# A change to a kernel

A Trainium2 kernel in Tile for eight cores. Each change is traced through the code before it is run; then its result is given, and at the end why.

## The inputs

From the reference program:

~~~python
D_MODEL = 1024
BATCH = 1
SEQ = 512
DEPTH = 1
PLE_DIM = 256
N_HEADS = 8
HEAD_DIM = 64
N_KV_HEADS = 2
HEADS_PER_GROUP = N_HEADS // N_KV_HEADS
L_CMP = 32
D_STRIDE = 16
CMP_HIDDEN = 256
L_SLC = 64
N_SEL = 16
WINDOW = 512
Q_BLOCK = 128
N_BUCKETS = 32
MAX_EXACT = N_BUCKETS // 2
MAX_DISTANCE = 128
D_CONV = D_MODEL // 2
CONV_WIDTH = 31
D_FF = 2816
FFN_CONV_WIDTH = 3
EPS = 1e-6
NEG = -1e30
FORCE = 1e4
N_CONV_IN = 2 * D_CONV
N_Q = N_HEADS * HEAD_DIM
N_KV = 6 * N_KV_HEADS * HEAD_DIM
N_NSA_GATE = 3 * N_HEADS
N_MERGE = 2 * D_MODEL
N_IN = N_CONV_IN + N_Q + N_KV + N_NSA_GATE + N_MERGE
kernel_name = "hybrid_conformer_nsa_gated_block"
_first_inputs = setup_float32
_narrow_inputs = setup_float32
~~~

## The kernel

This version passes the check below. Parts that the changes do not touch are left out, as marked.

~~~python
import numpy as np
import ml_dtypes
from concourse import mybir
import concourse.bass as bass
BF = mybir.dt.bfloat16
F32 = mybir.dt.float32
FR = mybir.dt.float32r
ALU = mybir.AluOpType
ACTF = mybir.ActivationFunctionType
AX = mybir.AxisListType
GROUPS = [list(range(8))]
W8 = ("core_a", "core_b", "hbm")
W4 = ("core_b", "hbm")
EPS = 1e-6
def input_shard_spec():
    return {
        "p": (None, None, W8, None),
        "rel_bias": (None, W8),
        "conv_dw_w": (None, None, W8),
        "conv_dw_b": (None, W8),
        "conv_ln_g": (None, W8),
        "conv_ln_b": (None, W8),
# ... lines 23 to 41 left out
def kernel(tc, ins, outs):
# ... lines 43 to 54 left out
    c_gm = nc.inline_tensor(gm)
    MULT, ADD, SUB, MAX, POW = ALU.mult, ALU.add, ALU.subtract, ALU.max, ALU.pow
    V, A, P, T, S = nc.vector, nc.scalar, nc.gpsimd, nc.tensor, nc.sync
    def stt(out, in0, s, in1, op0, op1, eng=None, **kw):
        return (eng or V).scalar_tensor_tensor(out=out, in0=in0, scalar=s, in1=in1, op0=op0, op1=op1, **kw)
    def ts(out, in0, s1, s2=None, op0=MULT, op1=None, eng=None):
        if s2 is None:
            return (eng or V).tensor_scalar(out=out, in0=in0, scalar1=s1, scalar2=None, op0=op0)
        else:
            return (eng or V).tensor_scalar(out=out, in0=in0, scalar1=s1, scalar2=s2, op0=op0, op1=op1)
    def tt(out, in0, in1, op, eng=None):
        return (eng or V).tensor_tensor(out=out, in0=in0, in1=in1, op=op)
    with tc.sbuf_pool(name="sb", bufs=1) as pool, \
            tc.tile_pool(name="ps", bufs=1, space=bass.MemoryType.PSUM) as psp, \
            tc.tile_pool(name="dr", bufs=1, space=bass.MemoryType.DRAM) as drp:
        def sb(shape, dt, name, tag=None):
            return pool.tile(shape, dt, name=name, tag=tag or name)
        def pg(shape, dt, name):
            return psp.tile(shape, dt, name=name, tag="g", bufs=7)
        wps = psp.tile([128, 512], F32, name="wps", tag="w", bufs=1)
        def warm(lhs, rhs, n):
            for _ in range(n):
                T.matmul(wps[0:lhs.shape[1], 0:rhs.shape[1]], lhs, rhs, start=True, stop=True)
        def gate(dma, inst):
            tc.add_manual_dep(dma.ins, inst.ins.name, mybir.DependencyInfo(mybir.DependencyClass.Sync, mybir.DependencyReason.DATA), reason="pace bulk loads")
        def send(sem, dst, src, pattern):
            kw = {"repeat": pattern} if "S" not in pattern.split("->")[0] else {"rearrange": pattern}
            n = cc.remote_dma_broadcast_einops(dst, src, remote_sem=cc.sems[sem], **kw)
            cc.wait_inc(cc.sems[sem], n, acquire=[dst])
        AG, A2A = "R p f -> S p R f", "R p S f -> S p R f"
        mats = sb([128, 448], BF, "mats")
        eye = mats[:, 0:128]
        eye2 = mats[:, 128:192]
        rev = mats[:, 320:448]
# ... lines 89 to 92 left out
        st3 = sb([32, 2, 64], BF, "st3")
        st4 = sb([8, 384], BF, "st4")
        hot = sb([33, 1040], BF, "hot")
        relc = sb([33, 1], BF, "relc")
        gmt = sb([128, 2], F32, "gmt")
        order = tc.manual_schedule()
        order.__enter__()
# ... lines 100 to 102 left out
        A.dma_start(out=mats[:], in_=c_mat[:, :])
        A.dma_start(out=st1[:], in_=ins["norm_mix"][0].rearrange("(k p) -> k p", p=128))
        nc.scalar.preload_act_table_set("exp_and_others")
        for i in range(2):
            S.dma_start(out=xr[:, i, :], in_=x[0, 128 * i:128 * i + 128, :])
        S.dma_start(out=relc[0:32, :], in_=ins["rel_bias"][:, :])
        S.dma_start(out=hot[:], in_=c_hot[:, :])
        for i in range(2, 4):
            S.dma_start(out=xr[:, i, :], in_=x[0, 128 * i:128 * i + 128, :])
        warm(wz[:, 0:128], wz[:], 7)
        pid = nc.partition_id()
        gid = pid // 4
        o64 = gid * 64
        wi = ins["w_in"][0].rearrange("(k p) c -> p k c", p=128)
        zp_cm = tc.sbuf_pool(name="zp", bufs=1)
        zp = zp_cm.__enter__()
        def zt(shape, dt, name, tag=None):
            return zp.tile(shape, dt, name=name, tag=tag or name)
        r_kk = zt([128, 8, 2, 64], BF, "r_kk")
        r_q = zt([128, 8, 68], BF, "r_q")
        r_v = zt([128, 8, 2, 64], BF, "r_v")
        r_a = zt([128, 8, 2, 64], BF, "r_a")
        r_u = zt([128, 8, 2, 64], BF, "r_u")
        r_m = zt([128, 8, 256], BF, "r_m")
        r_c1 = zt([128, 32, 64], BF, "r_c1")
        r_c2 = zt([64, 2, 64], BF, "r_c2")
        w_kk = zt([128, 8, 2, 64], FR, "w_kk")
        w_q = zt([128, 8, 68], FR, "w_q")
        w_v = zt([128, 8, 2, 64], FR, "w_v")
        w_a = zt([128, 8, 2, 64], FR, "w_a")
        w_u = zt([128, 8, 2, 64], FR, "w_u")
        w_m = zt([128, 8, 256], FR, "w_m")
        wc1 = zt([128, 32, 64], FR, "wc1")
        wc2 = zt([64, 2, 64], FR, "wc2")
        xT = zt([128, 8, 512], FR, "xT")
        blk = zt([128, 32, 32], FR, "blk")
        for j in range(2):
            S.dma_start(out=r_kk[:, :, j, :], in_=wi[:, :, bass.ds(o64 + (1792 + 256 * j), 64)])
        S.dma_start(out=r_q[:, :, 0:64], in_=wi[:, :, bass.ds(pid * 64 + 1024, 64)])
        S.dma_start(out=r_q[:, :, 64:68], in_=wi[:, :, bass.ds(pid * 3 + 2304, 4)])
        for j in range(2):
            S.dma_start(out=r_a[:, :, j, :], in_=wi[:, :, bass.ds(o64 + (1536 + 128 * j), 64)])
        for j in range(2):
            S.dma_start(out=r_v[:, :, j, :], in_=wi[:, :, bass.ds(o64 + (1920 + 256 * j), 64)])
        P.dma_start(out=st2[0:31, :], in_=ins["conv_dw_w"][0])
        P.dma_start(out=st2[31:32, :], in_=ins["conv_dw_b"][:, :])
        P.dma_start(out=st2[32:33, :], in_=ins["conv_ln_g"][:, :])
        P.dma_start(out=st2[33:34, :], in_=ins["conv_ln_b"][:, :])
        P.dma_start(out=brow[:], in_=ins["conv_dw_b"][:, :])
        P.dma_start(out=st3[:, 0, :], in_=ins["cmp_pe_k"][0])
        P.dma_start(out=st3[:, 1, :], in_=ins["cmp_pe_v"][0])
        xo = sb([128, 512], BF, "xo")
        pr = sb([64, 256], BF, "pr")
# ... lines 156 to 159 left out
        gl = sb([128, 512], BF, "gl")
        ones = sb([128, 128], FR, "ones")
        onesf = sb([128, 128], F32, "onesf")
        onesb = sb([1, 128], BF, "onesb")
        mhalf = sb([128, 4], F32, "mhalf")
        A2 = sb([128, 544], BF, "A2")
        rowv = sb([1, 1040], BF, "rowv")
        scr = drp.tile([1, 1040], BF, name="scr")
        tb = sb([128, 912], BF, "tb")
        gcol = sb([128, 8], F32, "gcol")
        ss = sb([128, 4], F32, "ss")
        junk = sb([128, 1024], BF, "junk", tag="shA")
        junk2 = sb([128, 1024], BF, "junk2", tag="shB")
        rst = sb([128, 4], F32, "rst")
        dg = sb([128, 4, 128], FR, "dg")
        eye4 = sb([4, 4], FR, "eye4")
        RB = sb([128, 512], F32, "RB")
        pe = sb([128, 32], F32, "pe")
        cw = sb([128, 34], F32, "cw")
        wv = sb([128, 16], BF, "wv")
        lng = sb([128, 2], F32, "lng")
        D = sb([128, 16, 64], BF, "D")
        kk = sb([128, 512], FR, "kk")
        qq = sb([128, 512], FR, "qq")
        za = sb([128, 512], FR, "za")
        vT = sb([128, 512], BF, "vT")
        vv = sb([128, 4, 128], BF, "vv")
        gT = sb([4, 512], FR, "gT")
        gt = sb([128, 4, 4], F32, "gt")
        hx = sb([64, 2, 32], F32, "hx")
        h2 = sb([64, 2, 32], F32, "h2")
        hg = sb([64, 2, 32], FR, "hg")
        ck = sb([64, 96], FR, "ck")
        cka = sb([64, 8, 96], FR, "cka")
        stl = sb([128, 8], F32, "stl")
        sta = sb([128, 8, 8], F32, "sta")
        gid_e = sb([64, 2, 64], FR, "gid_e")
        kc = sb([64, 32], FR, "kc")
        vc = sb([32, 64], BF, "vc")
        cm = sb([128, 4], F32, "cm")
        csum = sb([128, 4], F32, "csum")
        Pc = sb([128, 4, 32], BF, "Pc")
        rc = sb([128, 4], F32, "rc")
        cmask = sb([128, 1], F32, "cmask")
        PcT = sb([32, 4, 128], BF, "PcT")
        mga = sb([128, 8, 2, 64], BF, "mga")
        sred = sb([128, 8], F32, "sred")
# ... lines 207 to 211 left out
        PR = [sb([128, 2, 128 * i + 128], BF, "PR%d" % i) for i in range(4)]
# ... lines 213 to 216 left out
        dgs = sb([128, 4, 3, 128], BF, "dgs")
# ... lines 218 to 225 left out
        V.memset(mhalf[:], -0.5)
        V.memset(wv[:], 0.0)
        V.memset(blk[:, :, 31:32].bitcast(F32), 0.0)
        V.memset(ck[:].bitcast(F32), 0.0)
        V.memset(st4[:, 352:384], 0.0)
        V.memset(cmask[:], 1.0)
        V.memset(A2[:], 0.0)
        V.tensor_copy(ones[:], onesf[:])
        V.tensor_copy(foldr[:], mats[:, 192:320])
        V.tensor_copy(eye4[:], eye[0:4, 0:4])
        P.affine_select(out=cmask[:], in_=cmask[:], compare_op=ALU.is_ge, fill=0.0, base=-31, pattern=[[0, 1]], channel_multiplier=1)
        def sq(i, eng):
            if eng is A:
                A.activation(junk[:], xr[:, i, :], ACTF.Square, accum_out=ss[:, i:i + 1])
            else:
                stt(junk2[:], xr[:, i, :], 1.0, xr[:, i, :], MULT, MULT, accum_out=ss[:, i:i + 1])
        sq(0, A)
        pt = pg([128, 8], BF, "ptg")
        T.transpose(pt[:], st1[:], eye[0:8, 0:8])
        V.tensor_copy(gcol[:], pt[:])
        def xt(h, k2):
            pt = pg([128, 2, 256], BF, "ptx")
            for j in range(2):
                for i in range(2):
                    T.transpose(pt[:, j, 128 * i:128 * i + 128], xr[:, 2 * h + i, 128 * (2 * k2 + j):128 * (2 * k2 + j) + 128], eye)
            for j in range(2):
                k = 2 * k2 + j
                if j == 0:
                    ts(xT[:, k, 256 * h:256 * h + 256], pt[:, j], gcol[:, k:k + 1])
                else:
                    A.activation(xT[:, k, 256 * h:256 * h + 256], pt[:, j], ACTF.Copy, scale=gcol[:, k:k + 1])
        for k2 in range(4):
            xt(0, k2)
        pbs = []
        for o, n in ((0, 512), (512, 512), (1024, 16)):
            ps = pg([1, 512], F32, "pbias")
            T.matmul(ps[:, 0:n], relc[:], hot[:, o:o + n], start=True, stop=True)
            pbs.append((ps, o, n))
        for b_, (ps, o, n) in enumerate(pbs):
            (A.copy if b_ != 1 else V.tensor_copy)(rowv[:, o:o + n], ps[:, 0:n])
        P.tensor_copy(w_kk[:, 0:4], r_kk[:, 0:4])
        P.dma_start(out=scr[:, :], in_=rowv[:])
        for k2 in range(4):
            xt(1, k2)
        V.tensor_copy(w_kk[:, 4:8], r_kk[:, 4:8])
        sq(1, V)
        sq(2, A)
        sq(3, A)
        P.tensor_copy(w_q[:], r_q[:])
        P.tensor_copy(w_a[:], r_a[:])
        ts(rst[:], ss[:], 1.0 / 1024, EPS, MULT, ADD)
        tt(rst[:], rst[:], mhalf[:], POW, eng=P)
        sf = scr[:, :]
        P.dma_start(out=tb[:], in_=bass.AP(sf.tensor, sf.offset, [[1, 128], [1, 912]]))
        for j in range(2):
            S.dma_start(out=r_u[:, :, j, :], in_=wi[:, :, bass.ds(pid * 64 + 512 * j, 64)])
        S.dma_start(out=r_c1[0:64, :, :], in_=ins["w_ck1"][0].rearrange("(l d) h -> d l h", d=64))
        S.dma_start(out=r_c1[64:128, :, :], in_=ins["w_cv1"][0].rearrange("(l d) h -> d l h", d=64))
        S.dma_start(out=r_c2[:, 0, :], in_=ins["w_ck2"][0])
        S.dma_start(out=r_c2[:, 1, :], in_=ins["w_cv2"][0])
        S.dma_start(out=gmt[:], in_=c_gm[bass.ds(pid, 1), :].broadcast_to([128, 2]))
        P.tensor_copy(w_v[:], r_v[:])
        def zmm(wk, name, m=128):
            ps = pg([128, 512], F32, name)
            for k in range(8):
                T.matmul(ps[0:m, :], wk(k), xT[:, k, :], start=k == 0, stop=k == 7)
            return ps
        def fl(w):
            return lambda k: w[:, k].rearrange("p j c -> p (j c)")
        zkk = zmm(fl(w_kk), "zkk")
        pt = pg([64, 34], BF, "ptc")
        T.transpose(pt[:], st2[:], eye[0:34, 0:34])
        V.tensor_copy(cw[0:64, :], pt[:])
        V.tensor_copy(cw[64:128, :], pt[:])
        ts(wv[0:64, :], cw[0:64, 0:31:2], 0.5)
        ts(wv[64:128, 1:16], cw[64:128, 1:31:2], 0.5)
        ts(lng[:], cw[:, 32:34], 0.5)
        pt = pg([128, 32], BF, "ptp")
        T.transpose(pt[:], st3[:].rearrange("l j d -> l (j d)"), eye[0:32, 0:32])
        V.tensor_copy(pe[:], pt[:])
        zq = pg([128, 512], F32, "zq")
        for k in range(8):
            g_q = T.matmul(zq[0:68, :], w_q[:, k], xT[:, k, :], start=k == 0, stop=k == 7)
        for i in range(4):
            ts(dg[:, i, :], eye, rst[:, i:i + 1])
        zza = pg([128, 512], F32, "zza")
        prb = pg([128, 512], F32, "prb")
        for k in range(8):
            if k == 1:
                for i in range(4):
                    g_w = T.matmul(prb[:, 128 * i:128 * i + 128], ones[:], dg[:, i, :], start=True, stop=True)
            T.matmul(zza[:], fl(w_a)(k), xT[:, k, :], start=k == 0, stop=k == 7)
        A.copy(RB[:], prb[:])
        def bulk(g, out, in_):
            gate(S.dma_start(out=out, in_=in_), g)
        bulk(g_q, out=r_m[:], in_=wi[:, :, bass.ds(pid * 256 + 2328, 256)])
        for b_, nm_ in ((0, "w_conv_out"), (64, "w_attn_out")):
            for q in range(4):
                bulk(g_w, out=wca[b_:b_ + 64, 2 * q:2 * q + 2, :], in_=ins[nm_][0].rearrange("(r p) c -> p r c", p=64)[:, 2 * q:2 * q + 2, :])
        def ld_out(g, q):
            bulk(g, out=wout[:, 2 * q:2 * q + 2, :], in_=ins["w_out"][0].rearrange("(k p) c -> p k c", p=128)[:, 2 * q:2 * q + 2, :])
        ld_out(g_w, 0)
        ld_out(g_w, 1)
        for h in range(2):
            bulk(g_w, out=xo[64 * h:64 * h + 64, :], in_=x[0, bass.ds(pid * 64, 64), 512 * h:512 * h + 512])
        bulk(g_w, out=pr[:], in_=ins["p"][0, 0])
        for nm_, t in (("norm_ffn", gf), ("norm_ple", gp), ("norm_final", gl)):
            src = ins[nm_]
            for h in range(2):
                v = src[0:1, 512 * h:512 * h + 512] if nm_ != "norm_final" else src[512 * h:512 * h + 512].unsqueeze(0)
                bulk(g_w, out=t[64 * h:64 * h + 64, :], in_=v.broadcast_to([64, 512]))
        for gv in range(2):
            bulk(g_w, out=st4[3 * gv:3 * gv + 3, 0:352], in_=ins["ffn_dw_w"][0][:, bass.ds(pid * 352 + 2816 * gv, 352)])
            bulk(g_w, out=st4[6 + gv:7 + gv, 0:352], in_=ins["ffn_dw_b"][:, bass.ds(pid * 352 + 2816 * gv, 352)])
        P.tensor_copy(w_u[:], r_u[:])
        tt(kk[:], zkk[:], RB[:], MULT)
        stt(qq[0:64, :], zq[0:64, :], 0.125, RB[0:64, :], MULT, MULT)
        A.copy(qq[64:128, :], qq[0:64, :])
        tt(gT[:], zq[64:68, :], RB[64:68, :], MULT)
        zzv = zmm(fl(w_v), "zzv")
        P.tensor_copy(wc1[:, 0:16], r_c1[:, 0:16])
        tt(za[:], zza[:], RB[:], MULT)
        zav = za[:].rearrange("p (c l) -> p c l", l=16)
        P.tensor_copy(wc1[:, 16:32], r_c1[:, 16:32])
        for q in range(2):
            tt(blk[:, 16 * q:16 * q + 16, 0:31], zav[:, q:q + 31, :].rearrange("p c l -> p l c"),
               pe[:, 16 * q:16 * q + 16].unsqueeze(2).to_broadcast([128, 16, 31]), ADD, eng=(V, P)[q])
        P.tensor_copy(wc2[:], r_c2[:])
        tt(D[:], eye2.unsqueeze(1).to_broadcast([128, 16, 64]), wv[:].unsqueeze(2).to_broadcast([128, 16, 64]), MULT, eng=P)
        sps = {}
        def scores(i):
            n = 128 * (i + 1)
            sp = [pg([128, 512], F32, "sps%d" % b) for b in range(2)]
            sps[i] = sp
            for b in range(2):
                T.matmul(sp[b][:, 0:n], qq[64 * b:64 * b + 64, 128 * i:128 * i + 128], kk[64 * b:64 * b + 64, 0:n], start=True, stop=False)
            for b in range(2):
                T.matmul(sp[b][:, 0:n], rev, tb[:, 384 - 128 * i:384 - 128 * i + n], start=False, stop=True)
        def softmax(i):
            n = 128 * (i + 1)
            for b in range(2):
                V.tensor_reduce(out=nm[:, i, b:b + 1], in_=sps[i][b][:, 0:n], axis=AX.X, op=MAX, negate=True)
                A.activation(PR[i][:, b, 0:n], sps[i][b][:, 0:n], ACTF.Exp, bias=nm[:, i, b:b + 1], accum_out=sm[:, i, b:b + 1])
        def scales(i):
            V.reciprocal(rs[:, i, :], sm[:, i, :])
            tt(rs[:, i, :], rs[:, i, :], gt[:, i, 1:3], MULT)
            for b in range(2):
                ts(dgs[:, i, b, :], eye, rs[:, i, b:b + 1])
        def transp(i):
            n = 128 * (i + 1)
            pts = PTs[i]
            for b in range(2):
                ps = pg([128, 512], F32, "pPT")
                for j in range(i + 1):
                    T.matmul(ps[:, 128 * j:128 * j + 128], PR[i][:, b, 128 * j:128 * j + 128], dgs[:, i, b, :], start=True, stop=True)
                if b == 0 and i > 1:
                    V.tensor_copy(pts[:, b, 0:n], ps[:, 0:n])
                else:
                    A.copy(pts[:, b, 0:n], ps[:, 0:n])
        def values(i):
            for b in range(2):
                for j in range(i + 1):
                    T.matmul(po[i // 2][64:128, i % 2, :], vv[:, j, 64 * b:64 * b + 64], PTs[i][:, b, 128 * j:128 * j + 128], start=i % 2 == 0 and b == 0 and j == 0, stop=False)
        def mergegate(j, ps=None):
            ps = ps or zmm(lambda k: w_m[:, k, 128 * j:128 * j + 128], "zm%d" % j)
            tmp = sb([128, 512], F32, "mtmp%d" % j, tag="sh" + "CD"[j])
            tt(tmp[:], ps[:], RB[:], MULT)
            A.activation(mgt[:, :, j, :], tmp[:].rearrange("p (s f) -> p s f", s=8), ACTF.Tanh, scale=0.5)
            send(3 + j, mga[:, :, j, :], mgt[:, :, j, :], A2A)
        scores(0)
        softmax(0)
        pgt = pg([128, 4, 4], F32, "pgt")
        for i in range(4):
            T.matmul(pgt[:, i, :], gT[:, 128 * i:128 * i + 128], eye4[:], start=True, stop=True)
        A.activation(gt[:], pgt[:], ACTF.Tanh, scale=0.5)
        zzu = zmm(fl(w_u), "zu")
        tt(vT[:], zzv[:], RB[:], MULT)
        ts(gt[:], gt[:], 0.5, 0.5, MULT, ADD)
        scales(0)
        pvt = pg([128, 4, 128], BF, "pvt")
        for i in range(4):
            T.transpose(pvt[:, i, :], vT[:, 128 * i:128 * i + 128], eye)
        uz = sb([128, 512], F32, "uz", tag="shA")
        tu = sb([64, 512], F32, "tu", tag="shB")
        tt(uz[:], zzu[:], RB[:], MULT)
        A.activation(tu[:], uz[64:128, :], ACTF.Tanh, scale=0.5)
        scores(1)
        softmax(1)
        stt(A2[0:64, 32:544], tu[:], 1.0, uz[0:64, :], ADD, MULT)
        P.tensor_copy(w_m[:, :, 0:128], r_m[:, :, 0:128])
        P.tensor_copy(A2[64:128, 33:544], A2[0:64, 32:543])
        scores(2)
        softmax(2)
        A.copy(vv[:], pvt[:])
        P.tensor_copy(w_m[:, :, 128:256], r_m[:, :, 128:256])
        for j in range(2):
            ts(gid_e[:, j, :], eye[0:64, 0:64], gmt[0:64, j:j + 1], eng=P)
        scales(1)
        ph = [pg([64, 32], F32, "ph%d" % j) for j in range(2)]
        for l in range(32):
            for j in range(2):
                T.matmul(ph[j][:], wc1[64 * j:64 * j + 64, l, :], blk[64 * j:64 * j + 64, l, :], start=l == 0, stop=l == 31)
        pcv = pg([128, 4, 64], F32, "pcv")
        def conv(i):
            T.matmul(pcv[:, i, :], onesb[:], brow[:], start=True, stop=False)
            for m in range(16):
                T.matmul(pcv[:, i, :], A2[:, 2 + 2 * m + 128 * i:2 + 2 * m + 128 * i + 128], D[:, m, :], start=False, stop=m == 15)
        for i in range(3):
            conv(i)
        for j in range(2):
            V.tensor_copy(hx[:, j, :], ph[j][:])
        tt(h2[:], hx[:], hx[:], MULT)
        ts(h2[:], h2[:], 0.044715, 1.0, MULT, ADD)
        tt(h2[:], h2[:], hx[:], MULT)
        A.activation(h2[:], h2[:], ACTF.Tanh, scale=0.7978845608028654)
        scales(2)
        stt(hg[:], h2[:], 1.0, hx[:], ADD, MULT)
        pk = pg([64, 96], F32, "pk")
        T.matmul(pk[:, 0:32], wc2[:, 0, :], hg[:, 0, :], start=True, stop=True)
        T.matmul(pk[0:32, 32:96], hg[:, 1, :], wc2[:, 1, :], start=True, stop=True)
        A.copy(ck[:, 0:32], pk[:, 0:32])
        A.copy(ck[0:32, 32:96], pk[0:32, 32:96])
        send(0, cka[:], ck[:], AG)
        conv(3)
        sqt = sb([128, 4, 64], F32, "sqt", tag="shC")
        V.tensor_reduce(out=stl[:, 0:4], in_=pcv[:], axis=AX.X, op=ADD)
        A.activation(sqt[:], pcv[:], ACTF.Square)
        V.tensor_reduce(out=stl[:, 4:8], in_=sqt[:], axis=AX.X, op=ADD)
        send(1, sta[:], stl[:], AG)
        transp(0)
        transp(1)
        scores(3)
        softmax(3)
        transp(2)
        mgt = sb([128, 8, 2, 64], BF, "mgt", tag="hot")
        po = [pg([128, 2, 128], F32, "po%d" % j) for j in range(2)]
        values(0)
        values(1)
        pk2 = pg([64, 96], F32, "pk2")
        for r in range(8):
            g_bulk = T.matmul(pk2[:], gid_e[:, r // 4, :], cka[:, r, :], start=r == 0, stop=r == 7)
        ld_out(g_bulk, 2)
        ld_out(g_bulk, 3)
        wpl = sb([128, 2, 1024], BF, "wpl", tag="xr")
        bulk(g_bulk, out=wpl[:], in_=ins["w_ple"][0].rearrange("(k p) c -> p k c", p=128))
        V.tensor_copy(kc[:], pk2[:, 0:32])
        V.tensor_copy(vc[:], pk2[0:32, 32:96])
        V.tensor_reduce(out=sred[:], in_=sta[:].rearrange("p r f -> p f r"), axis=AX.X, op=ADD)
        ts(sred[:], sred[:], 1.0 / 512)
        tt(lv[:], sred[:, 0:4], sred[:, 0:4], MULT)
        stt(lv[:], sred[:, 4:8], EPS, lv[:], ADD, SUB)
        tt(lv[:], lv[:], mhalf[:], POW, eng=P)
        values(2)
        scales(3)
        pcb = pg([128, 4, 32], F32, "pcb")
        for i in range(4):
            T.matmul(pcb[:, i, :], qq[0:64, 128 * i:128 * i + 128], kc[:], start=True, stop=False)
            T.matmul(pcb[:, i, :], rev, tb[:, 415 - 128 * i:415 - 128 * i + 497:16], start=False, stop=True)
        V.tensor_reduce(out=cm[:], in_=pcb[:], axis=AX.X, op=MAX, negate=True)
        for i in range(4):
            A.activation(Pc[:, i, :], pcb[:, i, :], ACTF.Exp, bias=cm[:, i:i + 1], accum_out=csum[:, i:i + 1])
        transp(3)
        stt(nmu[:], sred[:, 0:4], -1.0, lv[:], MULT, MULT)
        for i in range(4):
            A.activation(cn[:, i, :], pcv[:, i, :], ACTF.Identity, scale=lv[:, i:i + 1], bias=nmu[:, i:i + 1])
        zm0 = zmm(lambda k: w_m[:, k, 0:128], "zm0")
        V.reciprocal(rc[:], csum[:])
        tt(rc[:], rc[:], gt[:, :, 0], MULT)
        tt(rc[:, 0:1], rc[:, 0:1], cmask[:], MULT)
        for i in (2, 3):
            ts(dgs[:, i, 2, :], eye, rc[:, i:i + 1], eng=P)
        values(3)
        pcn = [pg([64, 2, 128], BF, "pcn%d" % j) for j in range(2)]
        for i in range(4):
            T.transpose(pcn[i // 2][:, i % 2, :], cn[:, i, :], eye)
        ppc = [pg([32, 2, 128], F32, "pPc%d" % j) for j in range(2)]
        for i in range(4):
            if i < 2:
                ts(dgs[:, i, 2, :], eye, rc[:, i:i + 1])
            T.matmul(ppc[i // 2][:, i % 2, :], Pc[:, i, :], dgs[:, i, 2, :], start=True, stop=True)
        mergegate(0, zm0)
        ld = sb([64, 2, 256], F32, "ld", tag="shA")
        th = sb([64, 2, 256], F32, "th", tag="shB")
        for h in range(2):
            A.activation(th[:, h], pcn[h][:].rearrange("p i r -> p (i r)"), ACTF.Tanh, scale=lng[0:64, 0:1], bias=lng[0:64, 1:2])
            ts(ld[:, 1 - h], pcn[1 - h][:].rearrange("p i r -> p (i r)"), lng[0:64, 0:1], lng[0:64, 1:2], MULT, ADD)
        V.tensor_copy(PcT[:, 0:2], ppc[0][:])
        A.copy(PcT[:, 2:4], ppc[1][:])
        for i in range(4):
            T.matmul(po[i // 2][64:128, i % 2, :], vc[:], PcT[:, i, :], start=False, stop=i % 2 == 1)
        for h in range(2):
            stt(ao[0:64, 256 * h:256 * h + 256], th[:, h], 1.0, ld[:, h], ADD, MULT)
        A.copy(ao[64:128, 256:512], po[1][64:128].rearrange("p i r -> p (i r)"))
        V.tensor_copy(ao[64:128, 0:256], po[0][64:128].rearrange("p i r -> p (i r)"))
        send(2, aoa[:], ao[:].rearrange("p (s f) -> p s f", s=8), A2A)
        mergegate(1)
        y0 = sb([128, 8, 64], F32, "y0", tag="shC")
        y1 = sb([128, 8, 64], F32, "y1", tag="shD")
# ... lines 524 to 532 left out
        for h in range(2):
            d = slice(4 * h, 4 * h + 4)
            stt(y1[:, d], mga[:, 2 * h:2 * h + 2].rearrange("p r j f -> p (r j) f"), 1.0, yc[h][:], ADD, MULT)
            stt(y0[:, d], mga[:, 4 + 2 * h:6 + 2 * h].rearrange("p r j f -> p (r j) f"), 1.0, ya[h][:], ADD, MULT)
            g_up = tt(yT[:, d], y1[:, d], y0[:, d], ADD)
        def rowmm(lhs, w, nk, name, kmap=lambda k: k):
            ps = pg([128, 512], F32, name)
            for k in range(nk):
                for h in range(2):
                    T.matmul(ps[64 * h:64 * h + 64, :], lhs[:, k, :], w[:, kmap(k), 512 * h:512 * h + 512], start=k == 0, stop=k == nk - 1)
            return ps
        x1 = sb([128, 512], F32, "x1")
        px = [pg([128, 256], F32, "px1") for _ in range(2)]
        for n in range(2):
            for k in range(8):
                for h in range(2):
                    T.matmul(px[n][64 * h:64 * h + 64, :], yT[:, k, :], wout[:, k, 512 * h + 256 * n:512 * h + 256 * n + 256], start=k == 0, stop=k == 7)
        zp_cm.__exit__(None, None, None)
        with tc.sbuf_pool(name="fp", bufs=1, reuse_waits="tile") as fp:
            def ft(shape, dt, name, tag=None):
                return fp.tile(shape, dt, name=name, tag=tag or name)
# ... lines 554 to 561 left out
            def rstd(xt, name):
                s2 = ft([128, 2], FR, name + "s")
                with nc.allow_low_precision(reason="sums of squares feed a float32r matmul"):
                    for h in range(2):
                        A.activation(jk[:, 256 * h:256 * h + 256], xt[:, 256 * h:256 * h + 256], ACTF.Square, accum_out=s2[:, h:h + 1])
                return rfin(s2, name)
            def rfin(s2, name):
                ps = pg([128, 1], F32, name + "p")
                for h in range(2):
                    T.matmul(ps[:], foldr[:], s2[:, h:h + 1], start=h == 0, stop=h == 1)
                rr = ft([128, 1], F32, name + "r")
                ts(rr[:], ps[:], EPS, op0=ADD)
                tt(rr[:], rr[:], mhalf[:, 0:1], POW, eng=P)
                return rr
# ... lines 576 to 620 left out
            def upmm(ps, t, gv, q):
                m = 128 if t < 2 else 96
                for k in range(4):
                    T.matmul(ps[0:m, :], wup[:, kmap[4 * q + k], 352 * gv + 128 * t:352 * gv + 128 * t + m], hav[q][:, :, k, :], start=q == 0 and k == 0, stop=q == 1 and k == 3)
            def upevac(ps, t, gv):
                m = 128 if t < 2 else 96
                ac = ft([128, 512], F32, "ac%d%d" % (t, gv), tag="ac%d" % ((2 * t + gv) % 4))
                ev = A.activation(ac[0:m], ps[0:m], ACTF.Identity, bias=fw[0:m, t, 6 + gv:7 + gv], scale=fw[0:m, t, 3 * gv + 2:3 * gv + 3])
                stt(ac[0:m, 1:512], ps[0:m, 0:511], fw[0:m, t, 3 * gv + 1:3 * gv + 2], ac[0:m, 1:512], MULT, ADD)
                stt(ac[0:m, 2:512], ps[0:m, 0:510], fw[0:m, t, 3 * gv:3 * gv + 1], ac[0:m, 2:512], MULT, ADD)
                res[t, gv] = ac
                return ev
            def upact(t):
                m = 128 if t < 2 else 96
                A.activation(res[t, 0][0:m], res[t, 0][0:m], ACTF.Gelu_apprx_tanh)
                tt(act[0:m, t, :], res[t, 0][0:m], res[t, 1][0:m], MULT)
# ... lines 637 to 657 left out
            def dn01(q, u):
                pdt = pg([128, 2, 256], F32, "pdn")
                pd[q, u] = pdt
                for t in range(2):
                    for j in range(2):
                        s = 2 * u + j
                        for h in range(2):
                            T.matmul(pdt[64 * h:64 * h + 64, j, :], act[:, t, 64 * s:64 * s + 64], wdn[:, t, 512 * h + 256 * q:512 * h + 256 * q + 256],
                                     start=t == 0 and j == 0, stop=False)
            def dn2(q, u):
                for j in range(2):
                    s = 2 * u + j
                    for h in range(2):
                        T.matmul(pd[q, u][64 * h:64 * h + 64, j, :], act[0:96, 2, 64 * s:64 * s + 64], wdn[0:96, 2, 512 * h + 256 * q:512 * h + 256 * q + 256],
                                 start=False, stop=j == 1)
                (V.tensor_copy if u % 2 == 0 else A.copy)(ds_[q][:, 2 * u:2 * u + 2, :], pd[q, u][:])
# ... lines 674 to 688 left out
            def gatemm(q):
                for k in range(4 * q, 4 * q + 4):
                    for h in range(2):
                        T.matmul(pgl[64 * h:64 * h + 64, :], xnT[q][:, k % 4, :], wpg[:, kmap[k], 512 * h:512 * h + 512], start=k == 0, stop=k == 7)
# ... lines 693 to 735 left out
~~~

## The check

Each version is built for the chip and then run in the instruction-level simulator with its race detector on. The run must end, and the outputs must be finite and agree with the reference within bounds. A version can fail by a data race, a semaphore race, a deadlock, NaN or inf, wrong values, a read of memory that it has not written, or a refusal by the build. The simulator fills memory that was never written with NaN and refuses most reads of bytes that still belong to an earlier tile. Tile gives a tile its slot at its first write; tiles of one tag take their slots in the order in which the code first writes them, while other ready work may be reordered; a deadlock over slots is found when the kernel is built.

## Change 1, to the kernel above

~~~diff
--- before.py
+++ after.py
@@ -137,13 +137,18 @@
         xT = zt([128, 8, 512], FR, "xT")
         blk = zt([128, 32, 32], FR, "blk")
         for j in range(2):
+            S.dma_start(out=r_a[:, :, j, :], in_=wi[:, :, bass.ds(o64 + (1536 + 128 * j), 64)])
+        for j in range(2):
+            S.dma_start(out=r_u[:, :, j, :], in_=wi[:, :, bass.ds(pid * 64 + 512 * j, 64)])
+        for j in range(2):
             S.dma_start(out=r_kk[:, :, j, :], in_=wi[:, :, bass.ds(o64 + (1792 + 256 * j), 64)])
         S.dma_start(out=r_q[:, :, 0:64], in_=wi[:, :, bass.ds(pid * 64 + 1024, 64)])
         S.dma_start(out=r_q[:, :, 64:68], in_=wi[:, :, bass.ds(pid * 3 + 2304, 4)])
-        for j in range(2):
-            S.dma_start(out=r_a[:, :, j, :], in_=wi[:, :, bass.ds(o64 + (1536 + 128 * j), 64)])
-        for j in range(2):
-            S.dma_start(out=r_v[:, :, j, :], in_=wi[:, :, bass.ds(o64 + (1920 + 256 * j), 64)])
+        S.dma_start(out=r_c1[0:64, :, :], in_=ins["w_ck1"][0].rearrange("(l d) h -> d l h", d=64))
+        S.dma_start(out=r_c1[64:128, :, :], in_=ins["w_cv1"][0].rearrange("(l d) h -> d l h", d=64))
+        S.dma_start(out=r_c2[:, 0, :], in_=ins["w_ck2"][0])
+        S.dma_start(out=r_c2[:, 1, :], in_=ins["w_cv2"][0])
+        S.dma_start(out=gmt[:], in_=c_gm[bass.ds(pid, 1), :].broadcast_to([128, 2]))
         P.dma_start(out=st2[0:31, :], in_=ins["conv_dw_w"][0])
         P.dma_start(out=st2[31:32, :], in_=ins["conv_dw_b"][:, :])
         P.dma_start(out=st2[32:33, :], in_=ins["conv_ln_g"][:, :])
@@ -171,6 +176,7 @@
         junk = sb([128, 1024], BF, "junk", tag="shA")
         junk2 = sb([128, 1024], BF, "junk2", tag="shB")
         rst = sb([128, 4], F32, "rst")
+        rsth = sb([128, 4], F32, "rsth")
         dg = sb([128, 4, 128], FR, "dg")
         eye4 = sb([4, 4], FR, "eye4")
         RB = sb([128, 512], F32, "RB")
@@ -263,28 +269,22 @@
             pbs.append((ps, o, n))
         for b_, (ps, o, n) in enumerate(pbs):
             (A.copy if b_ != 1 else V.tensor_copy)(rowv[:, o:o + n], ps[:, 0:n])
-        P.tensor_copy(w_kk[:, 0:4], r_kk[:, 0:4])
+        P.tensor_copy(w_a[:, 0:4], r_a[:, 0:4])
         P.dma_start(out=scr[:, :], in_=rowv[:])
         for k2 in range(4):
             xt(1, k2)
-        V.tensor_copy(w_kk[:, 4:8], r_kk[:, 4:8])
+        V.tensor_copy(w_a[:, 4:8], r_a[:, 4:8])
         sq(1, V)
         sq(2, A)
         sq(3, A)
-        P.tensor_copy(w_q[:], r_q[:])
-        P.tensor_copy(w_a[:], r_a[:])
+        P.tensor_copy(w_u[:], r_u[:])
+        V.tensor_copy(w_kk[:], r_kk[:])
         ts(rst[:], ss[:], 1.0 / 1024, EPS, MULT, ADD)
         tt(rst[:], rst[:], mhalf[:], POW, eng=P)
         sf = scr[:, :]
         P.dma_start(out=tb[:], in_=bass.AP(sf.tensor, sf.offset, [[1, 128], [1, 912]]))
         for j in range(2):
-            S.dma_start(out=r_u[:, :, j, :], in_=wi[:, :, bass.ds(pid * 64 + 512 * j, 64)])
-        S.dma_start(out=r_c1[0:64, :, :], in_=ins["w_ck1"][0].rearrange("(l d) h -> d l h", d=64))
-        S.dma_start(out=r_c1[64:128, :, :], in_=ins["w_cv1"][0].rearrange("(l d) h -> d l h", d=64))
-        S.dma_start(out=r_c2[:, 0, :], in_=ins["w_ck2"][0])
-        S.dma_start(out=r_c2[:, 1, :], in_=ins["w_cv2"][0])
-        S.dma_start(out=gmt[:], in_=c_gm[bass.ds(pid, 1), :].broadcast_to([128, 2]))
-        P.tensor_copy(w_v[:], r_v[:])
+            S.dma_start(out=r_v[:, :, j, :], in_=wi[:, :, bass.ds(o64 + (1920 + 256 * j), 64)])
         def zmm(wk, name, m=128):
             ps = pg([128, 512], F32, name)
             for k in range(8):
@@ -292,33 +292,63 @@
             return ps
         def fl(w):
             return lambda k: w[:, k].rearrange("p j c -> p (j c)")
-        zkk = zmm(fl(w_kk), "zkk")
         pt = pg([64, 34], BF, "ptc")
         T.transpose(pt[:], st2[:], eye[0:34, 0:34])
+        pt2 = pg([128, 32], BF, "ptp")
+        T.transpose(pt2[:], st3[:].rearrange("l j d -> l (j d)"), eye[0:32, 0:32])
+        zza = zmm(fl(w_a), "zza")
         V.tensor_copy(cw[0:64, :], pt[:])
         V.tensor_copy(cw[64:128, :], pt[:])
         ts(wv[0:64, :], cw[0:64, 0:31:2], 0.5)
         ts(wv[64:128, 1:16], cw[64:128, 1:31:2], 0.5)
         ts(lng[:], cw[:, 32:34], 0.5)
-        pt = pg([128, 32], BF, "ptp")
-        T.transpose(pt[:], st3[:].rearrange("l j d -> l (j d)"), eye[0:32, 0:32])
-        V.tensor_copy(pe[:], pt[:])
+        V.tensor_copy(pe[:], pt2[:])
+        zzu = zmm(fl(w_u), "zu")
+        for i in range(4):
+            ts(dg[:, i, :], eye, rst[:, i:i + 1])
+        ts(rsth[:], rst[:], 0.5)
+        V.tensor_copy(w_q[:], r_q[:])
+        zkk = pg([128, 512], F32, "zkk")
+        prb = pg([128, 512], F32, "prb")
+        for k in range(8):
+            if k == 3:
+                for i in range(4):
+                    g_w = T.matmul(prb[:, 128 * i:128 * i + 128], ones[:], dg[:, i, :], start=True, stop=True)
+            T.matmul(zkk[:], fl(w_kk)(k), xT[:, k, :], start=k == 0, stop=k == 7)
+        A.copy(RB[:], prb[:])
+        P.tensor_copy(wc1[:, 0:16], r_c1[:, 0:16])
         zq = pg([128, 512], F32, "zq")
         for k in range(8):
-            g_q = T.matmul(zq[0:68, :], w_q[:, k], xT[:, k, :], start=k == 0, stop=k == 7)
-        for i in range(4):
-            ts(dg[:, i, :], eye, rst[:, i:i + 1])
-        zza = pg([128, 512], F32, "zza")
-        prb = pg([128, 512], F32, "prb")
-        for k in range(8):
-            if k == 1:
-                for i in range(4):
-                    g_w = T.matmul(prb[:, 128 * i:128 * i + 128], ones[:], dg[:, i, :], start=True, stop=True)
-            T.matmul(zza[:], fl(w_a)(k), xT[:, k, :], start=k == 0, stop=k == 7)
-        A.copy(RB[:], prb[:])
+            T.matmul(zq[0:68, :], w_q[:, k], xT[:, k, :], start=k == 0, stop=k == 7)
+        tt(za[:], zza[:], RB[:], MULT)
+        zav = za[:].rearrange("p (c l) -> p c l", l=16)
+        def blocks(l0, l1, eng):
+            tt(blk[:, l0:l1, 0:31], zav[:, l0 // 16:l0 // 16 + 31, l0 % 16:l0 % 16 + l1 - l0].rearrange("p c l -> p l c"),
+               pe[:, l0:l1].unsqueeze(2).to_broadcast([128, l1 - l0, 31]), ADD, eng=eng)
+        blocks(22, 32, P)
+        blocks(0, 16, V)
+        blocks(16, 22, V)
+        uz = sb([128, 512], F32, "uz", tag="shA")
+        tu = sb([64, 512], F32, "tu", tag="shB")
+        tt(uz[:], zzu[:], RB[:], MULT)
+        A.activation(tu[:], uz[64:128, :], ACTF.Tanh, scale=0.5)
+        P.tensor_copy(w_v[:], r_v[:])
+        P.tensor_copy(wc1[:, 16:32], r_c1[:, 16:32])
+        P.tensor_copy(wc2[:], r_c2[:])
+        tt(kk[:], zkk[:], RB[:], MULT)
+        stt(A2[0:64, 32:544], tu[:], 1.0, uz[0:64, :], ADD, MULT)
+        P.tensor_copy(A2[64:128, 33:544], A2[0:64, 32:543])
+        tt(D[:], eye2.unsqueeze(1).to_broadcast([128, 16, 64]), wv[:].unsqueeze(2).to_broadcast([128, 16, 64]), MULT, eng=P)
+        for h in range(2):
+            P.tensor_copy(w_m[:, :, 128 * h:128 * h + 128], r_m[:, :, 128 * h:128 * h + 128])
+        for j in range(2):
+            ts(gid_e[:, j, :], eye[0:64, 0:64], gmt[0:64, j:j + 1], eng=P)
+        stt(qq[0:64, :], zq[0:64, :], 0.125, RB[0:64, :], MULT, MULT)
+        A.copy(gT[:], zq[64:68, :])
+        A.copy(qq[64:128, :], qq[0:64, :])
         def bulk(g, out, in_):
             gate(S.dma_start(out=out, in_=in_), g)
-        bulk(g_q, out=r_m[:], in_=wi[:, :, bass.ds(pid * 256 + 2328, 256)])
+        bulk(g_w, out=r_m[:], in_=wi[:, :, bass.ds(pid * 256 + 2328, 256)])
         for b_, nm_ in ((0, "w_conv_out"), (64, "w_attn_out")):
             for q in range(4):
                 bulk(g_w, out=wca[b_:b_ + 64, 2 * q:2 * q + 2, :], in_=ins[nm_][0].rearrange("(r p) c -> p r c", p=64)[:, 2 * q:2 * q + 2, :])
@@ -337,21 +367,6 @@
         for gv in range(2):
             bulk(g_w, out=st4[3 * gv:3 * gv + 3, 0:352], in_=ins["ffn_dw_w"][0][:, bass.ds(pid * 352 + 2816 * gv, 352)])
             bulk(g_w, out=st4[6 + gv:7 + gv, 0:352], in_=ins["ffn_dw_b"][:, bass.ds(pid * 352 + 2816 * gv, 352)])
-        P.tensor_copy(w_u[:], r_u[:])
-        tt(kk[:], zkk[:], RB[:], MULT)
-        stt(qq[0:64, :], zq[0:64, :], 0.125, RB[0:64, :], MULT, MULT)
-        A.copy(qq[64:128, :], qq[0:64, :])
-        tt(gT[:], zq[64:68, :], RB[64:68, :], MULT)
-        zzv = zmm(fl(w_v), "zzv")
-        P.tensor_copy(wc1[:, 0:16], r_c1[:, 0:16])
-        tt(za[:], zza[:], RB[:], MULT)
-        zav = za[:].rearrange("p (c l) -> p c l", l=16)
-        P.tensor_copy(wc1[:, 16:32], r_c1[:, 16:32])
-        for q in range(2):
-            tt(blk[:, 16 * q:16 * q + 16, 0:31], zav[:, q:q + 31, :].rearrange("p c l -> p l c"),
-               pe[:, 16 * q:16 * q + 16].unsqueeze(2).to_broadcast([128, 16, 31]), ADD, eng=(V, P)[q])
-        P.tensor_copy(wc2[:], r_c2[:])
-        tt(D[:], eye2.unsqueeze(1).to_broadcast([128, 16, 64]), wv[:].unsqueeze(2).to_broadcast([128, 16, 64]), MULT, eng=P)
         sps = {}
         def scores(i):
             n = 128 * (i + 1)
@@ -386,81 +401,87 @@
             for b in range(2):
                 for j in range(i + 1):
                     T.matmul(po[i // 2][64:128, i % 2, :], vv[:, j, 64 * b:64 * b + 64], PTs[i][:, b, 128 * j:128 * j + 128], start=i % 2 == 0 and b == 0 and j == 0, stop=False)
-        def mergegate(j, ps=None):
-            ps = ps or zmm(lambda k: w_m[:, k, 128 * j:128 * j + 128], "zm%d" % j)
+        zm = {}
+        def zmerge(j, k0, k1):
+            if k0 == 0:
+                zm[j] = pg([128, 512], F32, "zm%d" % j)
+            for k in range(k0, k1):
+                T.matmul(zm[j][:], w_m[:, k, 128 * j:128 * j + 128], xT[:, k, :], start=k == 0, stop=k == 7)
+        def mergegate(j):
+            ps = zm[j]
             tmp = sb([128, 512], F32, "mtmp%d" % j, tag="sh" + "CD"[j])
             tt(tmp[:], ps[:], RB[:], MULT)
             A.activation(mgt[:, :, j, :], tmp[:].rearrange("p (s f) -> p s f", s=8), ACTF.Tanh, scale=0.5)
             send(3 + j, mga[:, :, j, :], mgt[:, :, j, :], A2A)
+        ph = [pg([64, 32], F32, "ph%d" % j) for j in range(2)]
+        zzv = pg([128, 512], F32, "zzv")
+        def hidden(l0, l1):
+            for l in range(l0, l1):
+                for j in range(2):
+                    T.matmul(ph[j][:], wc1[64 * j:64 * j + 64, l, :], blk[64 * j:64 * j + 64, l, :], start=l == 0, stop=l == 31)
+        def vproj(k0, k1):
+            for k in range(k0, k1):
+                T.matmul(zzv[:], fl(w_v)(k), xT[:, k, :], start=k == 0, stop=k == 7)
+        pgt = pg([128, 4, 4], F32, "pgt")
+        for l in range(0, 16, 4):
+            hidden(l, l + 4)
+            vproj(l // 4, l // 4 + 1)
         scores(0)
         softmax(0)
-        pgt = pg([128, 4, 4], F32, "pgt")
         for i in range(4):
             T.matmul(pgt[:, i, :], gT[:, 128 * i:128 * i + 128], eye4[:], start=True, stop=True)
-        A.activation(gt[:], pgt[:], ACTF.Tanh, scale=0.5)
-        zzu = zmm(fl(w_u), "zu")
-        tt(vT[:], zzv[:], RB[:], MULT)
+        scores(1)
+        for i in range(4):
+            A.activation(gt[:, i, :], pgt[:, i, :], ACTF.Tanh, scale=rsth[:, i:i + 1])
         ts(gt[:], gt[:], 0.5, 0.5, MULT, ADD)
+        softmax(1)
         scales(0)
-        pvt = pg([128, 4, 128], BF, "pvt")
-        for i in range(4):
-            T.transpose(pvt[:, i, :], vT[:, 128 * i:128 * i + 128], eye)
-        uz = sb([128, 512], F32, "uz", tag="shA")
-        tu = sb([64, 512], F32, "tu", tag="shB")
-        tt(uz[:], zzu[:], RB[:], MULT)
-        A.activation(tu[:], uz[64:128, :], ACTF.Tanh, scale=0.5)
-        scores(1)
-        softmax(1)
-        stt(A2[0:64, 32:544], tu[:], 1.0, uz[0:64, :], ADD, MULT)
-        P.tensor_copy(w_m[:, :, 0:128], r_m[:, :, 0:128])
-        P.tensor_copy(A2[64:128, 33:544], A2[0:64, 32:543])
+        for l in range(16, 32, 4):
+            hidden(l, l + 4)
+            vproj(l // 4, l // 4 + 1)
         scores(2)
+        scales(1)
+        for j in range(2):
+            A.copy(hx[:, j, :], ph[j][:])
+        A.copy(vT[:], zzv[:])
+        tt(h2[:], hx[:], hx[:], MULT)
+        ts(h2[:], h2[:], 0.044715, 1.0, MULT, ADD)
+        tt(h2[:], h2[:], hx[:], MULT)
+        A.activation(h2[:], h2[:], ACTF.Tanh, scale=0.7978845608028654)
         softmax(2)
-        A.copy(vv[:], pvt[:])
-        P.tensor_copy(w_m[:, :, 128:256], r_m[:, :, 128:256])
-        for j in range(2):
-            ts(gid_e[:, j, :], eye[0:64, 0:64], gmt[0:64, j:j + 1], eng=P)
-        scales(1)
-        ph = [pg([64, 32], F32, "ph%d" % j) for j in range(2)]
-        for l in range(32):
-            for j in range(2):
-                T.matmul(ph[j][:], wc1[64 * j:64 * j + 64, l, :], blk[64 * j:64 * j + 64, l, :], start=l == 0, stop=l == 31)
+        stt(hg[:], h2[:], 1.0, hx[:], ADD, MULT)
         pcv = pg([128, 4, 64], F32, "pcv")
         def conv(i):
             T.matmul(pcv[:, i, :], onesb[:], brow[:], start=True, stop=False)
             for m in range(16):
                 T.matmul(pcv[:, i, :], A2[:, 2 + 2 * m + 128 * i:2 + 2 * m + 128 * i + 128], D[:, m, :], start=False, stop=m == 15)
-        for i in range(3):
-            conv(i)
-        for j in range(2):
-            V.tensor_copy(hx[:, j, :], ph[j][:])
-        tt(h2[:], hx[:], hx[:], MULT)
-        ts(h2[:], h2[:], 0.044715, 1.0, MULT, ADD)
-        tt(h2[:], h2[:], hx[:], MULT)
-        A.activation(h2[:], h2[:], ACTF.Tanh, scale=0.7978845608028654)
-        scales(2)
-        stt(hg[:], h2[:], 1.0, hx[:], ADD, MULT)
+        conv(0)
+        conv(1)
         pk = pg([64, 96], F32, "pk")
         T.matmul(pk[:, 0:32], wc2[:, 0, :], hg[:, 0, :], start=True, stop=True)
         T.matmul(pk[0:32, 32:96], hg[:, 1, :], wc2[:, 1, :], start=True, stop=True)
         A.copy(ck[:, 0:32], pk[:, 0:32])
         A.copy(ck[0:32, 32:96], pk[0:32, 32:96])
         send(0, cka[:], ck[:], AG)
+        pvt = pg([128, 4, 128], BF, "pvt")
+        for i in range(4):
+            T.transpose(pvt[:, i, :], vT[:, 128 * i:128 * i + 128], eye)
+        conv(2)
         conv(3)
+        scales(2)
         sqt = sb([128, 4, 64], F32, "sqt", tag="shC")
         V.tensor_reduce(out=stl[:, 0:4], in_=pcv[:], axis=AX.X, op=ADD)
         A.activation(sqt[:], pcv[:], ACTF.Square)
+        scores(3)
         V.tensor_reduce(out=stl[:, 4:8], in_=sqt[:], axis=AX.X, op=ADD)
         send(1, sta[:], stl[:], AG)
+        for i in range(4):
+            A.activation(vv[:, i, :], pvt[:, i, :], ACTF.Copy, scale=rst[:, i:i + 1])
+        softmax(3)
         transp(0)
         transp(1)
-        scores(3)
-        softmax(3)
-        transp(2)
         mgt = sb([128, 8, 2, 64], BF, "mgt", tag="hot")
         po = [pg([128, 2, 128], F32, "po%d" % j) for j in range(2)]
-        values(0)
-        values(1)
         pk2 = pg([64, 96], F32, "pk2")
         for r in range(8):
             g_bulk = T.matmul(pk2[:], gid_e[:, r // 4, :], cka[:, r, :], start=r == 0, stop=r == 7)
@@ -468,51 +489,53 @@
         ld_out(g_bulk, 3)
         wpl = sb([128, 2, 1024], BF, "wpl", tag="xr")
         bulk(g_bulk, out=wpl[:], in_=ins["w_ple"][0].rearrange("(k p) c -> p k c", p=128))
-        V.tensor_copy(kc[:], pk2[:, 0:32])
-        V.tensor_copy(vc[:], pk2[0:32, 32:96])
+        A.copy(kc[:], pk2[:, 0:32])
+        A.copy(vc[:], pk2[0:32, 32:96])
+        transp(2)
+        values(0)
+        values(1)
+        pcb = pg([128, 4, 32], F32, "pcb")
+        for i in range(4):
+            T.matmul(pcb[:, i, :], qq[0:64, 128 * i:128 * i + 128], kc[:], start=True, stop=False)
+            T.matmul(pcb[:, i, :], rev, tb[:, 415 - 128 * i:415 - 128 * i + 497:16], start=False, stop=True)
+        zmerge(0, 0, 8)
+        V.tensor_reduce(out=cm[:], in_=pcb[:], axis=AX.X, op=MAX, negate=True)
+        scales(3)
+        transp(3)
+        for i in range(4):
+            A.activation(Pc[:, i, :], pcb[:, i, :], ACTF.Exp, bias=cm[:, i:i + 1], accum_out=csum[:, i:i + 1])
         V.tensor_reduce(out=sred[:], in_=sta[:].rearrange("p r f -> p f r"), axis=AX.X, op=ADD)
         ts(sred[:], sred[:], 1.0 / 512)
         tt(lv[:], sred[:, 0:4], sred[:, 0:4], MULT)
         stt(lv[:], sred[:, 4:8], EPS, lv[:], ADD, SUB)
         tt(lv[:], lv[:], mhalf[:], POW, eng=P)
         values(2)
-        scales(3)
-        pcb = pg([128, 4, 32], F32, "pcb")
-        for i in range(4):
-            T.matmul(pcb[:, i, :], qq[0:64, 128 * i:128 * i + 128], kc[:], start=True, stop=False)
-            T.matmul(pcb[:, i, :], rev, tb[:, 415 - 128 * i:415 - 128 * i + 497:16], start=False, stop=True)
-        V.tensor_reduce(out=cm[:], in_=pcb[:], axis=AX.X, op=MAX, negate=True)
-        for i in range(4):
-            A.activation(Pc[:, i, :], pcb[:, i, :], ACTF.Exp, bias=cm[:, i:i + 1], accum_out=csum[:, i:i + 1])
-        transp(3)
+        zmerge(1, 0, 4)
+        mergegate(0)
+        values(3)
         stt(nmu[:], sred[:, 0:4], -1.0, lv[:], MULT, MULT)
         for i in range(4):
             A.activation(cn[:, i, :], pcv[:, i, :], ACTF.Identity, scale=lv[:, i:i + 1], bias=nmu[:, i:i + 1])
-        zm0 = zmm(lambda k: w_m[:, k, 0:128], "zm0")
         V.reciprocal(rc[:], csum[:])
         tt(rc[:], rc[:], gt[:, :, 0], MULT)
         tt(rc[:, 0:1], rc[:, 0:1], cmask[:], MULT)
-        for i in (2, 3):
-            ts(dgs[:, i, 2, :], eye, rc[:, i:i + 1], eng=P)
-        values(3)
+        ppc = [pg([32, 2, 128], F32, "pPc%d" % j) for j in range(2)]
+        for i in range(4):
+            ts(dgs[:, i, 2, :], eye, rc[:, i:i + 1])
+            T.matmul(ppc[i // 2][:, i % 2, :], Pc[:, i, :], dgs[:, i, 2, :], start=True, stop=True)
         pcn = [pg([64, 2, 128], BF, "pcn%d" % j) for j in range(2)]
         for i in range(4):
             T.transpose(pcn[i // 2][:, i % 2, :], cn[:, i, :], eye)
-        ppc = [pg([32, 2, 128], F32, "pPc%d" % j) for j in range(2)]
-        for i in range(4):
-            if i < 2:
-                ts(dgs[:, i, 2, :], eye, rc[:, i:i + 1])
-            T.matmul(ppc[i // 2][:, i % 2, :], Pc[:, i, :], dgs[:, i, 2, :], start=True, stop=True)
-        mergegate(0, zm0)
+        zmerge(1, 4, 8)
+        V.tensor_copy(PcT[:, 0:2], ppc[0][:])
+        A.copy(PcT[:, 2:4], ppc[1][:])
+        for i in range(4):
+            T.matmul(po[i // 2][64:128, i % 2, :], vc[:], PcT[:, i, :], start=False, stop=i % 2 == 1)
         ld = sb([64, 2, 256], F32, "ld", tag="shA")
         th = sb([64, 2, 256], F32, "th", tag="shB")
         for h in range(2):
             A.activation(th[:, h], pcn[h][:].rearrange("p i r -> p (i r)"), ACTF.Tanh, scale=lng[0:64, 0:1], bias=lng[0:64, 1:2])
             ts(ld[:, 1 - h], pcn[1 - h][:].rearrange("p i r -> p (i r)"), lng[0:64, 0:1], lng[0:64, 1:2], MULT, ADD)
-        V.tensor_copy(PcT[:, 0:2], ppc[0][:])
-        A.copy(PcT[:, 2:4], ppc[1][:])
-        for i in range(4):
-            T.matmul(po[i // 2][64:128, i % 2, :], vc[:], PcT[:, i, :], start=False, stop=i % 2 == 1)
         for h in range(2):
             stt(ao[0:64, 256 * h:256 * h + 256], th[:, h], 1.0, ld[:, h], ADD, MULT)
         A.copy(ao[64:128, 256:512], po[1][64:128].rearrange("p i r -> p (i r)"))
~~~

### Trace

1. The hunks, in order.
 - Loads: `r_a`, `r_u`, `r_kk`, `r_q`, `r_c1`, `r_c2` and `gmt` now come first on the S queue; `r_v` moves behind the `tb` load.
 - A new tile `rsth` [128, 4] F32.
 - Casts: `w_a` in halves on P and V, `w_u` on P, `w_kk` on V.
 - Projections in the order `zza`, `zzu`, `zkk` with `prb` inside at k == 3, then `zq` (PSUM tag `g`, 7 slots). `blocks` splits `blk` at 22 and 16. `uz`, `tu` (tags shA, shB), `A2`, `D`, the `w_m` casts and `gid_e` are moved up; `gT` is copied unscaled.
 - `bulk(g_w, out=r_m[:], ...)` replaces the `g_q` gate; the old block of casts after the bulk loads is removed.
 - `zmerge`, `hidden` and `vproj` interleave matmuls; `gt` is scaled by `rsth`, `vv` by `rst`.
 - The tail order changes for `pcb`, `zm`, `ppc`, `pcn`, `PcT`.

2. Early loads and casts. Each cast needs its raw tile written before it in the code. `r_a[:, :, j, :]` for j = 0, 1 precedes `P.tensor_copy(w_a[:, 0:4], r_a[:, 0:4])` and the V half 4:8. `r_u` and `r_kk` are loaded in the first group, before `w_u` and `w_kk`. `r_q` is loaded as 0:64 and 64:68 before `V.tensor_copy(w_q[:], r_q[:])`. `r_v` is loaded after `tb`, and `P.tensor_copy(w_v[:], r_v[:])` comes later still. `wc1` and `wc2` read `r_c1` and `r_c2`, both loaded at the top. These all close on a DMA printed above the read.

3. `rsth`. Its writer is `ts(rsth[:], rst[:], 0.5)`, after `rst` is finished by the POW on P. Its reader is `scale=rsth[:, i:i + 1]`, far below. Is the scaling the same function? Formerly `gT = z * RB`, then tanh(0.5·gT). Now `pgt[:, i, :]` holds raw z for tokens 128i to 128i+127 on the partitions, and `rst[:, i]` is the statistic of `xr[:, i, :]`, the same tokens. So tanh(0.5·rst·z) results, equal up to rounding. The Trainium skill's ScalarE page gives func(scale·in + bias) with a per-partition scale, so the operand is legal.

4. `vv`. `vT` is now the raw `zzv`; `pvt[:, i, :]` has tokens on partitions, and `scale=rst[:, i:i + 1]` multiplies per token. The values agree.

5. `blocks`. (22, 32): `zav[:, 1:32, 6:16]`, with `pe[:, 22:32]`. (0, 16): `zav[:, 0:31, 0:16]`. (16, 22): `zav[:, 1:32, 0:6]`. Together l = 0 to 31 once each, with the old offset q = l // 16. Column 31 still comes from the memset. Closed.

6. The moved `w_m` casts. The new lines are

 `for h in range(2):`
 `P.tensor_copy(w_m[:, :, 128 * h:128 * h + 128], r_m[:, :, 128 * h:128 * h + 128])`

 Who writes `r_m` before them? The printed loads above include `r_a`, `r_u`, `r_kk`, `r_q`, `r_c1`, `r_c2`, `gmt` and then `r_v`; none names `r_m`. The one printed write is `bulk(g_w, out=r_m[:], in_=wi[:, :, bass.ds(pid * 256 + 2328, 256)])`. It stands after `def bulk`, which itself follows the `w_m` loop, the `gid_e` loop, `stt(qq...)` and two A copies. For h = 0 the read covers columns 0:128 and for h = 1 columns 128:256, so all 8·256 elements on each of 128 partitions are read ahead of their load.

7. Could the order be rescued? Dependencies follow the order in which the code traces accesses, so the later DMA is a write after the read: the DMA waits for the cast, not the cast for the DMA. The gate adds only a wait of that DMA on `g_w`. In the old code the load at the first `bulk` preceded `P.tensor_copy(w_m[:, :, 0:128], ...)`, which stood after `scores(1)`; the move reversed the pair. `r_m` is a `zt` tile with its own tag, `tag or name`, so no other tile of that name fills it. Its bytes in the `zp` pool are either never written or another tile's. The read has no valid data on any schedule.

8. Does that make a cycle? The cast needs nothing from the DMA, `g_w` needs `ones` and `dg`, and the DMA follows both. No loop arises here.

9. PSUM slots, tag `g`. Around the projections: `zza`, `zzu`, `zkk`, `prb`, `zq` is 5. During `scores(1)`: `ph` twice, `zzv`, `pgt`, two `sps` is 6. At `transp(3)`: `pcv`, `po0`, `pcb`, `zm0` and two `pPT` is at most 6. At `pcn`: `po0`, `po1`, `zm1`, two `ppc`, two `pcn` is 7, after `mergegate(0)` has read `zm0` and the `cn` activations have read `pcv`. Seven slots hold it, and `PcT` then frees `ppc`.

10. Accumulation bits. `vproj(l // 4, l // 4 + 1)` runs k = 0, 1, 2, 3 for l = 0, 4, 8, 12 and k = 4 to 7 for l = 16 to 28, with start only at k = 0. `ph[0]`, `ph[1]` and `zzv` occupy separate banks, so one group's start does not clear another's bits; the Trainium skill's PSUM page bounds the clearing to one bank. `zm1` pauses between k = 3 and k = 4, again in its own bank. `values` still runs 0, 1, 2, 3.

11. Shared SBUF tags. `uz` and `tu` are written after `junk` and `junk2` have served `sq`; `ld` and `th` follow their last reads. `sqt` is reduced before `mtmp0` takes shC. `mgt` takes the place of `hot` long after the `pbias` matmuls. Closed.

12. Weighing. Steps 2 to 5 and 9 to 11 close. Step 6 remains and holds on every schedule: the P engine casts `r_m` before any load of it. NaN in `w_m` would be the consequence, but the read of unwritten bytes comes first. The forecast is a read of memory that was never written.

Verdict before the run: it reads memory that it has not written, or goes out of bounds (chance of passing: 3 in 100).

### Result

The version read memory that it had not written, or went out of bounds.

~~~text
concourse.bass_interp.WorkerFailure: Worker process crashed during simulation: 1 (exit code 1), 2 (exit code 1), 3 (exit code 1), 4 (exit code 1), 5 (exit code 1), 6 (exit code 1), 7 (exit code 1), 8 (exit code 1)
Worker 1 raised RuntimeError: Attempt to read data for sbuf tensor r_m_152 (id: 22) accessed memory that's uninitialized
(The other workers' errors are in this exception's `raised`, and on stderr.)
~~~

## Trying a fix

Step 6 found this fault: `r_m_152` in the message is `r_m`, which the moved `w_m` casts read before its only printed load. A repair must trace that load first; lifting `bulk` and the load above the casts keeps the early casts and the `g_w` gate.

~~~diff
--- before.py
+++ after.py
@@ -340,4 +340,7 @@
         P.tensor_copy(A2[64:128, 33:544], A2[0:64, 32:543])
         tt(D[:], eye2.unsqueeze(1).to_broadcast([128, 16, 64]), wv[:].unsqueeze(2).to_broadcast([128, 16, 64]), MULT, eng=P)
+        def bulk(g, out, in_):
+            gate(S.dma_start(out=out, in_=in_), g)
+        bulk(g_w, out=r_m[:], in_=wi[:, :, bass.ds(pid * 256 + 2328, 256)])
         for h in range(2):
             P.tensor_copy(w_m[:, :, 128 * h:128 * h + 128], r_m[:, :, 128 * h:128 * h + 128])
@@ -347,7 +350,4 @@
         A.copy(gT[:], zq[64:68, :])
         A.copy(qq[64:128, :], qq[0:64, :])
-        def bulk(g, out, in_):
-            gate(S.dma_start(out=out, in_=in_), g)
-        bulk(g_w, out=r_m[:], in_=wi[:, :, bass.ds(pid * 256 + 2328, 256)])
         for b_, nm_ in ((0, "w_conv_out"), (64, "w_attn_out")):
             for q in range(4):
~~~

The casts become reads after the DMA's write and wait for it. The DMA waits for `g_w`, whose `dg` needs only the earlier POW on P, so no cycle arises. No tile is added; tag `g` still peaks at seven with two `pcn`, two `ppc`, two `po` and `zm1`. What remains is a second fault hidden behind the first, in the reordered tail or in a left-out line that still names `g_q`. That risk looks small. Chance of passing: 88 in 100.

The patched version was refused by the build.

~~~text
(Matmult: I-1068)Source Kernel "test_kernel:timed_kernel"File "kernel.py",line 594 [INTERNAL_ERROR] [NCC_IXCG864] ISA check failed - Please open a support ticket at https:/issues/new. You may also be able to obtain more information using the 'XLA_IR_DEBUG' and 'XLA_HLO_DEBUG' environment variables.
~~~

### A second try, on top of the first

The message is no longer about `r_m`. The build now refuses Matmult I-1068 at line 594. Counting forward from the marker "lines 554 to 561 left out", `T.matmul(ps[:], foldr[:], s2[:, h:h + 1], ...)` in `rfin` is old line 571, and the hunks add 23 lines, which gives 594. The change does not touch that line, and the message names no violated rule. It is the printed float32r product with only one moving column. What the change can alter there is likely placement, since `rsth` adds a tile to pool `sb`, below `fp`. A repair can give `rfin` a less special operand format and restore the layout: read both operands as F32, and put the 0.5 into the copy of `gT`, so that `rsth` is not needed.

~~~diff
--- before.py
+++ after.py
@@ -177,5 +177,4 @@
         junk2 = sb([128, 1024], BF, "junk2", tag="shB")
         rst = sb([128, 4], F32, "rst")
-        rsth = sb([128, 4], F32, "rsth")
         dg = sb([128, 4, 128], FR, "dg")
         eye4 = sb([4, 4], FR, "eye4")
@@ -307,5 +306,4 @@
         for i in range(4):
             ts(dg[:, i, :], eye, rst[:, i:i + 1])
-        ts(rsth[:], rst[:], 0.5)
         V.tensor_copy(w_q[:], r_q[:])
         zkk = pg([128, 512], F32, "zkk")
@@ -348,5 +346,5 @@
             ts(gid_e[:, j, :], eye[0:64, 0:64], gmt[0:64, j:j + 1], eng=P)
         stt(qq[0:64, :], zq[0:64, :], 0.125, RB[0:64, :], MULT, MULT)
-        A.copy(gT[:], zq[64:68, :])
+        A.activation(gT[:], zq[64:68, :], ACTF.Copy, scale=0.5)
         A.copy(qq[64:128, :], qq[0:64, :])
         for b_, nm_ in ((0, "w_conv_out"), (64, "w_attn_out")):
@@ -433,5 +431,5 @@
         scores(1)
         for i in range(4):
-            A.activation(gt[:, i, :], pgt[:, i, :], ACTF.Tanh, scale=rsth[:, i:i + 1])
+            A.activation(gt[:, i, :], pgt[:, i, :], ACTF.Tanh, scale=rst[:, i:i + 1])
         ts(gt[:], gt[:], 0.5, 0.5, MULT, ADD)
         softmax(1)
@@ -592,5 +590,5 @@
                 ps = pg([128, 1], F32, name + "p")
                 for h in range(2):
-                    T.matmul(ps[:], foldr[:], s2[:, h:h + 1], start=h == 0, stop=h == 1)
+                    T.matmul(ps[:], foldr[:].bitcast(F32), s2[:, h:h + 1].bitcast(F32), start=h == 0, stop=h == 1)
                 rr = ft([128, 1], F32, name + "r")
                 ts(rr[:], ps[:], EPS, op0=ADD)
~~~

The refused matmul now reads plain F32 on both sides, so a rule tied to float32r with one column no longer applies, and pool `sb` holds the same tiles as before the change. The gate stays tanh(rst · 0.5 · z), since halving is exact. The risk is that the unnamed rule concerns something else, such as the waits on this instruction or a tile placed by a left-out line. The diagnosis rests on a line number, so confidence is moderate. Chance of passing: 60 in 100.

The patched version passed the check.

The run confirms that lifting the `r_m` load cures the unwritten read; the early casts stay. It does not show which part of the second try ended the refusal: F32 operands in `rfin`, which is one hunk, or dropping `rsth`, which takes the other four. No run tested the two parts apart. The patch gives up float32r there and the tile `rsth`. Placement was a guess, and the declarations of `foldr` and the left-out `fp` tiles were not seen. The patched version was not run on a chip.

## Why change 1 failed

The deciding rule is how Tile makes dependencies: they follow the order in which accesses are traced, so a load traced after a cast becomes a write that waits for the read. In the original kernel the first `bulk` call stood above both casts of `w_m`, and that order protected them. The patched version has the load directly above the moved casts, behind the line that fills `D`.

The runs showed a second fault, a refusal by the build. Its message names a line but no rule, and the line in `rfin` is one that the change leaves as it was. What the runs bear out is narrow: with both operands read as F32 and without `rsth` the version passes. Whether operand format or placement decided it stays open.

A chip would be harmed by the first fault too: by the code's order `w_m` would take whatever stale bytes SBUF held, and the merge gates would be computed from them, with no error to be expected. Not run.

The trace in hindsight. The forecast for change 1 was right, and steps 6 and 7 decided it. The trace has no step on the refusal that showed once the first fault was gone; the first try called the risk of a hidden fault small, at 88 in 100, and that was too sure.

Step 9's count can be checked. It gives "`pcv`, `po0`, `pcb`, `zm0` and two `pPT` is at most 6" at `transp(3)`. The line `po = [pg([128, 2, 128], F32, "po%d" % j) for j in range(2)]` makes two tiles, and `values(1)` has already written only `po[0]`, since 1 // 2 = 0; `po[1]` is first written by `values(2)`, which follows. So the count of 6 stands.

Step 1's "come first on the S queue" holds only from the `w_in` loads on, since the `xr`, `relc` and `hot` loads are issued on S before them. Step 8 found no loop, and the simulation of change 1 did begin. The patched version keeps the tail order, the slots and the scaling of `vv` by `rst`, and its pass agrees with steps 4, 5 and 9 to 11.

To carry over. When a change moves a cast or copy earlier, find the line that loads its source and confirm that it still comes before the moved read in the code, since the dependency follows that order.
